# Rescheduling the GLA log-decay step (`lg`, `lnz`, `la`) among the rotary query work on the Scalar and Vector engines

A Trainium2 kernel in raw Bass, reviewed for correctness before it was run.

## The reference

~~~python
import math
import jax, jax.numpy as jnp
from jax import lax
import numpy as np
D_MODEL = 1024
BATCH = 1
SEQ = 256
DEPTH = 1
EPS = 1e-5
ROPE_THETA = 10000.0
GLA_HEADS = 4
GLA_DK = 64
GLA_DV = 128
GLA_GATE_RANK = 16
GLA_GATE_TEMP = 16.0
GLA_CHUNK = 64
GLA_QK = GLA_HEADS * GLA_DK
GLA_V = GLA_HEADS * GLA_DV
DIL_PAIRS = ((128, 1), (512, 4), (2048, 16))
DIL_GROUPS = 3
DIL_HEADS = 4
DIL_HEAD_DIM = 128
DIL_BLOCK = 128
DIL_W = DIL_GROUPS * DIL_HEADS * DIL_HEAD_DIM
DIL_OUT = DIL_HEADS * DIL_HEAD_DIM
N_BRANCHES = 2
MEM_LEN = 256
XATTN_HEADS = 4
XATTN_HEAD_DIM = 128
N_EXPERTS = 32
TOP_K = 4
D_FF = D_MODEL
SWIGLU_ALPHA = 1.702
SWIGLU_LIMIT = 7.0
MOE_BLOCK = 256
IN_SIZES = (GLA_QK, GLA_QK, GLA_V, GLA_V, GLA_GATE_RANK, DIL_W, DIL_W, DIL_W)
D_IN = 2 * GLA_QK + 2 * GLA_V + GLA_GATE_RANK + 3 * DIL_W
kernel_name = "hybrid_gla_dilated_moe_block"
def rms_norm(x, g):
    xf = x.astype(jnp.float32)
    y = xf * lax.rsqrt(jnp.mean(xf * xf, axis=-1, keepdims=True) + EPS)
    return (y * g.astype(jnp.float32)).astype(x.dtype)
def apply_rotary(t, positions):
    half = t.shape[-1] // 2
    inv_freq = ROPE_THETA ** (-jnp.arange(half, dtype=jnp.float32) / half)
    ang = positions.astype(jnp.float32)[..., None] * inv_freq
    ang = ang.reshape(ang.shape[:2] + (1,) * (t.ndim - 3) + (half,))
    cos, sin = jnp.cos(ang), jnp.sin(ang)
    tf = t.astype(jnp.float32)
    t1, t2 = tf[..., :half], tf[..., half:]
    return jnp.concatenate([t1 * cos - t2 * sin, t2 * cos + t1 * sin], axis=-1).astype(t.dtype)
def gla_chunked(q, k, v, log_a):
    B_, S_, H, dk = q.shape
    dv = v.shape[-1]
    n = S_ // GLA_CHUNK
    def chunks(t):
        return t.astype(jnp.float32).reshape(B_, n, GLA_CHUNK, H, t.shape[-1]).transpose(1, 0, 3, 2, 4)
    causal = jnp.tril(jnp.ones((GLA_CHUNK, GLA_CHUNK), dtype=bool))
    def step(state, xs):
        qc, kc, vc, lac = xs
        bcum = jnp.cumsum(lac, axis=2)
        blast = bcum[:, :, -1]
        inter = jnp.einsum('bhck,bhkv->bhcv', qc * jnp.exp(bcum), state)
        diff = bcum[:, :, :, None, :] - bcum[:, :, None, :, :]
        decay = jnp.exp(jnp.where(causal[None, None, :, :, None], diff, -jnp.inf))
        scores = jnp.einsum('bhtsk,bhsk->bhts', qc[:, :, :, None, :] * decay, kc)
        intra = jnp.einsum('bhts,bhsv->bhtv', scores, vc)
        k_dec = kc * jnp.exp(blast[:, :, None, :] - bcum)
        new_state = jnp.exp(blast)[..., None] * state + jnp.einsum('bhsk,bhsv->bhkv', k_dec, vc)
        return new_state, inter + intra
    state0 = jnp.zeros((B_, H, dk, dv), jnp.float32)
    _, o = lax.scan(step, state0, (chunks(q), chunks(k), chunks(v), chunks(log_a)))
    return o.transpose(1, 0, 3, 2, 4).reshape(B_, S_, H, dv)
def dilated_window_attention(q, k, v, window, dilation):
    B_, S_, H, dh = q.shape
    span = window // dilation
    L = S_ // dilation
    nb = -(-L // DIL_BLOCK)
    Lp = nb * DIL_BLOCK
    def to_blocks(t):
        t = t.reshape(B_, L, dilation, H, dh).transpose(0, 2, 1, 3, 4)
        t = jnp.pad(t, ((0, 0), (0, 0), (0, Lp - L), (0, 0), (0, 0)))
        return t.reshape(B_, dilation, nb, DIL_BLOCK, H, dh)
    def with_prev(t):
        prev = jnp.pad(t[:, :, :-1], ((0, 0), (0, 0), (1, 0), (0, 0), (0, 0), (0, 0)))
        return jnp.concatenate([prev, t], axis=3)
    qb = to_blocks(q)
    kc = with_prev(to_blocks(k))
    vc = with_prev(to_blocks(v))
    s = jnp.einsum('bpnqhd,bpnkhd->bpnhqk', qb, kc).astype(jnp.float32)
    qi = jnp.arange(DIL_BLOCK)[:, None] + DIL_BLOCK
    kj = jnp.arange(2 * DIL_BLOCK)[None, :]
    dist = qi - kj
    band = (dist >= 0) & (dist <= span)
    has_prev = (jnp.arange(nb)[:, None, None] > 0) | (kj >= DIL_BLOCK)[None]
    mask = band[None] & has_prev
    s = jnp.where(mask[None, None, :, None], s, -jnp.inf)
    lse = jax.nn.logsumexp(s, axis=-1)
    p = jnp.exp(s - lse[..., None])
    o = jnp.einsum('bpnhqk,bpnkhd->bpnqhd', p.astype(v.dtype), vc)
    o = o.reshape(B_, dilation, Lp, H, dh)[:, :, :L].transpose(0, 2, 1, 3, 4).reshape(B_, S_, H, dh)
    lse = lse.transpose(0, 1, 2, 4, 3).reshape(B_, dilation, Lp, H)[:, :, :L]
    lse = lse.transpose(0, 2, 1, 3).reshape(B_, S_, H)
    return o, lse
def hybrid_mixer(a, positions, w_in, w_gla_a2, b_gla_a2, gla_norm_g, w_branch_gla, w_branch_dil,
                 w_branch_gate, b_branch_gate, w_mix_out):
    B_, S_, _ = a.shape
    proj = a @ w_in
    offs = [int(o) for o in np.cumsum(IN_SIZES)[:-1]]
    q_g, k_g, v_g, r_g, a_lr, q_d, k_d, v_d = jnp.split(proj, offs, axis=-1)
    q_g = q_g.reshape(B_, S_, GLA_HEADS, GLA_DK) * (GLA_DK ** -0.5)
    k_g = k_g.reshape(B_, S_, GLA_HEADS, GLA_DK)
    v_g = v_g.reshape(B_, S_, GLA_HEADS, GLA_DV)
    gate_logit = (a_lr @ w_gla_a2 + b_gla_a2).astype(jnp.float32)
    log_a = (jax.nn.log_sigmoid(gate_logit) / GLA_GATE_TEMP).reshape(B_, S_, GLA_HEADS, GLA_DK)
    o_g = gla_chunked(q_g, k_g, v_g, log_a)
    o_g = o_g * lax.rsqrt(jnp.mean(o_g * o_g, axis=-1, keepdims=True) + EPS)
    o_g = o_g.reshape(B_, S_, GLA_V) * gla_norm_g.astype(jnp.float32)
    o_g = (o_g * jax.nn.silu(r_g.astype(jnp.float32))).astype(a.dtype)
    shp = (B_, S_, DIL_GROUPS, DIL_HEADS, DIL_HEAD_DIM)
    q_d = apply_rotary(q_d.reshape(shp), positions) * (DIL_HEAD_DIM ** -0.5)
    k_d = apply_rotary(k_d.reshape(shp), positions)
    v_d = v_d.reshape(shp)
    outs, lses = [], []
    for g, (window, dilation) in enumerate(DIL_PAIRS):
        o_i, lse_i = dilated_window_attention(q_d[:, :, g], k_d[:, :, g], v_d[:, :, g], window, dilation)
        outs.append(o_i)
        lses.append(lse_i)
    o_all = jnp.stack(outs, axis=2)
    wts = jax.nn.softmax(jnp.stack(lses, axis=2), axis=2)
    o_d = jnp.sum(wts[..., None] * o_all.astype(jnp.float32), axis=2)
    o_d = o_d.reshape(B_, S_, DIL_OUT).astype(a.dtype)
    gates = jax.nn.sigmoid((a @ w_branch_gate + b_branch_gate).astype(jnp.float32))
    g_gla, g_dil = gates[..., :D_MODEL], gates[..., D_MODEL:]
    merged = g_gla * (o_g @ w_branch_gla).astype(jnp.float32) + g_dil * (o_d @ w_branch_dil).astype(jnp.float32)
    return merged.astype(a.dtype) @ w_mix_out
def memory_cross_attention(c, mem, mem_norm_g, w_xq, w_xkv, w_xo):
    B_, S_, _ = c.shape
    q = (c @ w_xq).reshape(B_, S_, XATTN_HEADS, XATTN_HEAD_DIM) * (XATTN_HEAD_DIM ** -0.5)
    kv = (rms_norm(mem, mem_norm_g) @ w_xkv).reshape(B_, MEM_LEN, 2, XATTN_HEADS, XATTN_HEAD_DIM)
    k, v = kv[:, :, 0], kv[:, :, 1]
    s = jnp.einsum('bshd,bmhd->bhsm', q, k).astype(jnp.float32)
    p = jax.nn.softmax(s, axis=-1)
    o = jnp.einsum('bhsm,bmhd->bshd', p.astype(v.dtype), v).reshape(B_, S_, XATTN_HEADS * XATTN_HEAD_DIM)
    return o @ w_xo
def clamped_swiglu(glu, lin):
    glu = jnp.minimum(glu, SWIGLU_LIMIT)
    lin = jnp.clip(lin, -SWIGLU_LIMIT, SWIGLU_LIMIT)
    return glu * jax.nn.sigmoid(SWIGLU_ALPHA * glu) * (lin + 1.0)
def moe_ffn(f, w_router, b_router, w_gate, b_gate, w_up, b_up, w_down, b_down):
    B_, S_, D = f.shape
    M = B_ * S_
    hf = f.reshape(M, D)
    logits = (hf @ w_router).astype(jnp.float32) + b_router.astype(jnp.float32)
    top_logit, top_e = lax.top_k(logits, TOP_K)
    gate = jax.nn.softmax(top_logit, axis=-1)
    P = M * TOP_K
    e_flat = top_e.reshape(P)
    tok_flat = jnp.arange(P, dtype=jnp.int32) // TOP_K
    g_flat = gate.reshape(P)
    order = jnp.argsort(e_flat)
    e_sorted = e_flat[order]
    counts = jnp.bincount(e_flat, length=N_EXPERTS)
    start = jnp.cumsum(counts) - counts
    padded = ((counts + MOE_BLOCK - 1) // MOE_BLOCK) * MOE_BLOCK
    pend = jnp.cumsum(padded)
    pstart = pend - padded
    dest = pstart[e_sorted] + (jnp.arange(P) - start[e_sorted])
    L = (-(-P // MOE_BLOCK) + N_EXPERTS) * MOE_BLOCK
    row_tok = jnp.full((L,), M, jnp.int32).at[dest].set(tok_flat[order])
    row_gate = jnp.zeros((L,), jnp.float32).at[dest].set(g_flat[order])
    n_blocks = L // MOE_BLOCK
    block_e = jnp.minimum(jnp.searchsorted(pend, jnp.arange(n_blocks) * MOE_BLOCK, side='right'),
                          N_EXPERTS - 1)
    h_pad = jnp.concatenate([hf, jnp.zeros((1, D), hf.dtype)], axis=0)
    xs = h_pad[row_tok].reshape(n_blocks, MOE_BLOCK, D)
    def expert_block(args):
        xb, e = args
        glu = xb @ w_gate[e] + b_gate[e]
        lin = xb @ w_up[e] + b_up[e]
        return clamped_swiglu(glu, lin) @ w_down[e] + b_down[e]
    ys = lax.map(expert_block, (xs, block_e)).reshape(L, D).astype(jnp.float32) * row_gate[:, None]
    out = jnp.zeros((M + 1, D), jnp.float32).at[row_tok].add(ys)[:M]
    return out.reshape(B_, S_, D).astype(f.dtype)
def setup_inputs(seed: int = 0) -> dict:
    key = jax.random.key(seed)
    ks = jax.random.split(key, 32)
    D = D_MODEL
    nrm = lambda k, shape, fan_in: jax.random.normal(k, shape, jnp.float32) * (fan_in ** -0.5)
    gain = lambda k, shape: 1.0 + 0.02 * jax.random.normal(k, shape, jnp.float32)
    bias = lambda k, shape, s=0.02: s * jax.random.normal(k, shape, jnp.float32)
    x = jax.random.normal(ks[0], (BATCH, SEQ, D), jnp.float32)
    mem = jax.random.normal(ks[1], (BATCH, MEM_LEN, D), jnp.float32)
    offset = jax.random.randint(ks[2], (BATCH, 1), 0, 1024, dtype=jnp.int32)
    positions = jnp.arange(SEQ, dtype=jnp.int32)[None, :] + offset
    return {
        "x": x,
        "mem": mem,
        "positions": positions,
        "norm1_g": gain(ks[3], (DEPTH, D)),
        "w_in": nrm(ks[4], (DEPTH, D, D_IN), D),
        "w_gla_a2": nrm(ks[5], (DEPTH, GLA_GATE_RANK, GLA_QK), GLA_GATE_RANK),
        "b_gla_a2": bias(ks[6], (DEPTH, GLA_QK), 0.1),
        "gla_norm_g": gain(ks[7], (DEPTH, GLA_V)),
        "w_branch_gla": nrm(ks[8], (DEPTH, GLA_V, D), GLA_V),
        "w_branch_dil": nrm(ks[9], (DEPTH, DIL_OUT, D), DIL_OUT),
        "w_branch_gate": nrm(ks[10], (DEPTH, D, N_BRANCHES * D), D),
        "b_branch_gate": bias(ks[11], (DEPTH, N_BRANCHES * D)),
        "w_mix_out": nrm(ks[12], (DEPTH, D, D), D),
        "norm2_g": gain(ks[13], (DEPTH, D)),
        "mem_norm_g": gain(ks[14], (DEPTH, D)),
        "w_xq": nrm(ks[15], (DEPTH, D, XATTN_HEADS * XATTN_HEAD_DIM), D),
        "w_xkv": nrm(ks[16], (DEPTH, D, 2 * XATTN_HEADS * XATTN_HEAD_DIM), D),
        "w_xo": nrm(ks[17], (DEPTH, XATTN_HEADS * XATTN_HEAD_DIM, D), XATTN_HEADS * XATTN_HEAD_DIM),
        "norm3_g": gain(ks[18], (DEPTH, D)),
        "w_router": nrm(ks[19], (DEPTH, D, N_EXPERTS), D),
        "b_router": bias(ks[20], (DEPTH, N_EXPERTS), 0.01),
        "w_gate": nrm(ks[21], (DEPTH, N_EXPERTS, D, D_FF), D),
        "b_gate": bias(ks[22], (DEPTH, N_EXPERTS, D_FF)),
        "w_up": nrm(ks[23], (DEPTH, N_EXPERTS, D, D_FF), D),
        "b_up": bias(ks[24], (DEPTH, N_EXPERTS, D_FF)),
        "w_down": nrm(ks[25], (DEPTH, N_EXPERTS, D_FF, D), D_FF),
        "b_down": bias(ks[26], (DEPTH, N_EXPERTS, D)),
        "final_norm_g": gain(ks[27], (D,)),
    }
def reference(x, mem, positions, norm1_g, w_in, w_gla_a2, b_gla_a2, gla_norm_g, w_branch_gla,
              w_branch_dil, w_branch_gate, b_branch_gate, w_mix_out, norm2_g, mem_norm_g, w_xq, w_xkv,
              w_xo, norm3_g, w_router, b_router, w_gate, b_gate, w_up, b_up, w_down, b_down,
              final_norm_g):
    h = x
    for l in range(DEPTH):
        a = rms_norm(h, norm1_g[l])
        h = h + hybrid_mixer(a, positions, w_in[l], w_gla_a2[l], b_gla_a2[l], gla_norm_g[l],
                             w_branch_gla[l], w_branch_dil[l], w_branch_gate[l], b_branch_gate[l],
                             w_mix_out[l])
        c = rms_norm(h, norm2_g[l])
        h = h + memory_cross_attention(c, mem, mem_norm_g[l], w_xq[l], w_xkv[l], w_xo[l])
        f = rms_norm(h, norm3_g[l])
        h = h + moe_ffn(f, w_router[l], b_router[l], w_gate[l], b_gate[l], w_up[l], b_up[l],
                        w_down[l], b_down[l])
    return rms_norm(h, final_norm_g)
_drawn_inputs = setup_inputs
def setup_inputs(seed=0):
    import zlib
    import numpy as np
    out = dict(_drawn_inputs(seed))
    spreads = {}
    factors = {'gla_norm_g': 2.854,
     'b_branch_gate': 4.863,
     'norm2_g': 4.011,
     'mem_norm_g': 2.842,
     'b_gate': 6.466,
     'b_up': 22.514,
     'b_down': 24.591,
     'final_norm_g': 30.228,
     'norm3_g': 3.319,
     'b_router': 4.015}
    for name, (base, spread) in spreads.items():
        noise = np.random.default_rng([zlib.crc32(name.encode()), seed]).standard_normal(out[name].shape)
        drawn = base * np.exp(spread * noise) if base else spread * noise
        out[name] = __import__('jax').numpy.asarray(drawn.astype(out[name].dtype))
    for name, factor in factors.items():
        out[name] = (out[name] * factor).astype(out[name].dtype)
    return out
~~~

## The kernel before

This version passed the check below.

Parts that the change does not touch are left out, as marked.

~~~python
from collections import namedtuple
from contextlib import ExitStack
import numpy as np
import concourse.bass as bass
from concourse import mybir
F32 = mybir.dt.float32
F16 = mybir.dt.float16
I32 = mybir.dt.int32
U32 = mybir.dt.uint32
ALU = mybir.AluOpType
ACT = mybir.ActivationFunctionType
AX = mybir.AxisListType.X
P = 128
T = 256
TT = T // P
D = 1024
C = D // P
M = 256
EPS = 1e-5
DK = 64
GH = 4
DH = 128
NG = 3
NH = 4
SUB = 32
NSUB = P // SUB
E = 32
TOPK = 4
SLOTS = 64
EG = 4
GROUPS = E // EG
ROUNDS_AT = GROUPS // 2
ROUNDS = T // SLOTS
LIMIT = 7.0
ALPHA = 1.702
NEG = -1.0e30
FAR = 3.0e38
GLA_SCALE = DK ** -0.5
ATT_SCALE = DH ** -0.5
TWO_PI_HI = 6.28125
TWO_PI_LO = 2 * np.pi - TWO_PI_HI
MAGIC = 12582912.0
UNIT = 2048
NSLOT = 8
WIDE = 2 * UNIT
EARLY = 3
FIRST_SLOT = EARLY + 1
BANKS = 8
WARM = 41
HALVES = ["q_g", "k_g", "v_g0", "v_g1", "r_g0", "r_g1"]
# ... lines 51 to 53 left out
HALF = UNIT
WS = 64.0
FILLS = [f"x_T{i}" for i in range(4)] + ["q_g", "q_g1", "k_g", "alr", "v_g0", "v_g1", "r_g0", "r_g1", "lg"]
# ... lines 57 to 73 left out
SUMS = [f"acc{t}{n}" for t in range(TT) for n in range(2)]
FILLS += SUMS
assert len(set(FILLS)) == len(FILLS)
LAST_FILL = {k: k for k in HALVES if k in FILLS}
LAST_FILL.update({"q_g": "q_g1", "gla0": "bg1", "dil0": "bd1", "gla1": "bg3", "dil1": "bd3", "xv1": "xv11",
                  "xo0": "xo01", "xo1": "xo11"})
_TURNED = [f for f in FILLS if f != "q_g1"]
_N = _TURNED.index("f_T0")
BANK = {f: 4 + SUMS.index(f) if f in SUMS else i % BANKS if i < _N else (i - _N + 2) % 4 for i, f in enumerate(_TURNED)}
BANK["q_g1"] = BANKS - 1
TURN = {f: sum(BANK[e] == BANK[f] for e in FILLS[:i]) for i, f in enumerate(FILLS)}
USES = [sum(BANK[f] == b for f in FILLS) for b in range(BANKS)]
# ... lines 86 to 89 left out
def _program(nc, A, out):
    ctx = ExitStack()
    with ctx:
        def sb(name, shape, dt=F32):
            return ctx.enter_context(nc.sbuf_tensor(name, shape, dt))
        def sem(name):
            return ctx.enter_context(nc.semaphore(name))
# ... lines 97 to 136 left out
        S = region(ring, at + 11264, 2, 9 * P)
        rot = region(ring, at + 11264, 2, 2, T)
        PT = region(ring, at + 13568, 2, NG, 3 * P)
        B = region(ring, at + 13568, 2, T)
# ... lines 141 to 143 left out
        sr = region(ring, 2560, TT, GH * P)
        la = region(ring, 3584, TT, T)
        raw = [region(ring, WIDE + i * HALF, HALF) for i in range(EARLY)]
        cut = [region(ring, WIDE + (EARLY + i) * HALF, HALF).bitcast(F16)
# ... lines 148 to 167 left out
        trig = region(reg_g, 2688, 3, T)
        lnz = region(reg_g, 3456, TT, T)
        gates = region(reg_g, 0, 2 * C, T)
        xP = region(reg_g, 0, NH, TT, M)
# ... lines 172 to 207 left out
        pt = [ctx.enter_context(nc.psum_tensor(f"bank{b}", [P, 512], F32)) for b in range(4)]
        sums = [ctx.enter_context(nc.psum_tensor(f"sums{t}", [P, D], F32)) for t in range(TT)]
# ... lines 210 to 224 left out
        mod_ready, masks_ready = sem("mod_ready"), sem("masks_ready")
        th_r, ln_ready, anchors, gla_exp, gla_qk, go_ss = (sem(n) for n in
            ("th_r", "ln_ready", "anchors", "gla_exp", "gla_qk", "go_ss"))
        s_ready, s_exp, s_prob, merged_sum, merged_ready = (sem(n) for n in
            ("s_ready", "s_exp", "s_prob", "merged_sum", "merged_ready"))
# ... lines 230 to 260 left out
        AHEAD = HALF // 2
        def width(name):
            return 512 if name[:3] in ("gla", "dil") or name[:2] == "xo" else 256
        ORDER = [(0, 0), (1, 0), (0, 1), (1, 1), (2, 0), (2, 1)]
        UPE = len(ORDER)
        EXTRA, SPARE = NSLOT + 1, NSLOT
        FIRST_PIECES = {10: 4, 11: 4, 12: 4, 13: 4, 14: 2, 15: 2}
        LAST_PIECES = {UPE * (EG - 1) + i: n for i, n in enumerate((4, 4, 4, 4, 2, 4))}
# ... lines 269 to 469 left out
                               pattern=[[1, P]], channel_multiplier=-1).then_inc(consts, 1)
            pool.memset(ones[:], 1.0).then_inc(consts, 1)
            pool.memset(kS, 0.0).then_inc(consts, 1)
            pool.iota(iota_s[:], pattern=[[1, SLOTS]], base=1, channel_multiplier=0,
                      allow_small_or_imprecise_dtypes=True).then_inc(consts, 1)
            pool.iota(diff_i, pattern=[[1, P]], base=T, channel_multiplier=-1).then_inc(consts, 1)
            pool.wait_ge(w_low, 4)
            pool.dma_start(bT[:], A["b_gate_up"]).then_inc(ld_route, 16)
            pool.dma_start(memx, A["mem"][0].rearrange("(t p) d -> p t d", p=P)).then_inc(ld_mem, 16)
            pool.dma_start(w_rt[:], A["w_router"]).then_inc(ld_route, 16)
            pool.dma_start(b_rt[:], A["b_router"].to_broadcast([P, E])).then_inc(ld_route, 16)
            pool.dma_start(g3[:], A["norm3_g"]).then_inc(ld_route, 16)
            link(pool.memset(masks[:, 0:2, :], 0.0))
            pool.affine_select(out=masks[:, 0, :], in_=masks[:, 0, :], compare_op=ALU.is_ge, fill=NEG, base=0,
                               pattern=[[1, P]], channel_multiplier=-1).then_inc(masks_ready, 1)
            pool.wait_ge(mod_ready, 1)
            for m in (1, 3, 5):
                pool.affine_select(out=masks[:, m, :], in_=masks[:, m, :], compare_op=ALU.is_ge, fill=NEG,
                                   base=0, pattern=[[-1, P]], channel_multiplier=1).then_inc(masks_ready, 1)
            root(2, 4)
            root(8, 12)
            root(12, 16)
            root(4, 6)
            root(6, 8)
            emptied(pool, "all")
            pool.tensor_scalar(over[:], st[:, 60:61], 0.0, None, ALU.is_gt).then_inc(over_ready, 1)
            pool.wait_ge(first_round.h_full, 2 * (SPARE // UPE) + 2)
            pool.dma_start(b_dn[0:E, :], A["b_down"][0]).then_inc(ld_late, 16)
            pool.dma_start(gfin, A["final_norm_g"].rearrange("(a n) -> a n", a=1).to_broadcast([P, D]))\
                .then_inc(ld_late, 16)
            root(56, 57)
            root(57, 58)
        @block.scalar
        def _(act):
            link = chain(act, act_chain)
            act.dma_start(h[:, 1, :], A["x"][0, P:T, :]).then_inc(ld_x[1], 16)
            act.dma_start(vT[:], A["vecs"]).then_inc(ld_ahead, 16)
            def copy(dst, src):
                return act.activation(dst, src, ACT.Copy)
            def unscaled(dst, src):
                return act.activation(dst, src, ACT.Copy, scale=1 / WS)
            def free_bank(name):
                return free[BANK[name]]
            halves = [0]
            def cut_ahead(name, ahead=2):
                while halves[0] < min(HALVES.index(name) + ahead + 1, len(HALVES)):
                    u = halves[0]
                    halves[0] += 1
                    act.wait_ge(half_ld[u % EARLY], 16 * (u // EARLY + 1))
                    if u >= EARLY:
                        take(act, LAST_FILL[HALVES[u - EARLY]])
                    act.activation(cut[u % EARLY][:, 0, :], raw[u % EARLY], ACT.Copy, scale=WS).then_inc(w_high, 1)
            def high(dst, src, scale):
                act.activation(dst, src, ACT.Copy, scale=scale).then_inc(x_high, 1)
            def high_T(prefix, q, dst, gain):
                b = take(act, f"{prefix}{q}")
                for i in range(2):
                    high(dst[:, 0, 2 * q + i, :], b[:, i * T:(i + 1) * T], gain[:, 2 * q + i:2 * q + i + 1])
            def squares(norm, src, junk, t, part, n):
                act.activation(junk[:, t, part * n:(part + 1) * n], src[:, t, part * n:(part + 1) * n], ACT.Square,
                               accum_out=ssq[:, norm, t, part:part + 1]).then_inc(norm_ss, 1)
            act.wait_ge(ld_x[0], 16)
            squares(0, h, xn, 0, 0, D)
            act.wait_ge(ld_ahead, 32)
            act.activation(cut[0][:, 0, 0:AHEAD], raw[0][:, 0:AHEAD], ACT.Copy, scale=WS).then_inc(ahead_act, 1)
            halves[0] = 1
            act.wait_ge(half_ld[0], 16)
            act.activation(cut[0][:, 0, AHEAD:], raw[0][:, AHEAD:], ACT.Copy, scale=WS).then_inc(w_high, 1)
            act.wait_ge(ahead_dve, 1)
            for q in range(4):
                high_T("x_T", q, aT, vT[:, 0:8])
            cut_ahead("q_g")
            act.wait_ge(ld_small, 16 * 4)
            act.activation(w_alr16[:, 0], w_alr, ACT.Copy, scale=WS).then_inc(alr_cut, 1)
            for i in range(2):
                b = take(act, ("q_g", "q_g1")[i])
                unscaled(qg[:, i, :], b[:, 0:T]).then_inc(free_bank(("q_g", "q_g1")[i]), 1)
            cut_ahead("v_g0")
            for name, dst in (("k_g", kg),):
                cut_ahead(name)
                b = take(act, name)
                unscaled(dst.rearrange("p a b -> p (a b)"), b[:]).then_inc(free_bank(name), 1)
            b = take(act, "alr")
            act.wait_ge(consts, 7)
            act.activation(alr, b[:, 0:T], ACT.Copy, scale=1 / WS).then_inc(free_bank("alr"), 1)
            def two_tiles(b):
                return b[:].rearrange("p (t n) -> p t n", t=TT)
            for a in range(2):
                cut_ahead(f"v_g{a}")
                b = take(act, f"v_g{a}")
                unscaled(vg[:, :, a * 256:(a + 1) * 256], two_tiles(b)).then_inc(free_bank(f"v_g{a}"), 1)
            for a in range(2):
                cut_ahead(f"r_g{a}")
                b = take(act, f"r_g{a}")
                act.activation(sr[:, :, a * 256:(a + 1) * 256], two_tiles(b), ACT.Tanh, scale=0.5 / WS)\
                    .then_inc(th_r, 1)
            cut_ahead("q_d00")
            for i in range(2):
                act.wait_ge(trig_in, i + 1)
                act.activation(cs[:, i, :], trig[:, 2, :], ACT.Sin).then_inc(trig_out, 1)
            b = take(act, "lg")
            link(act.activation(lnz.rearrange("p a b -> p (a b)"), b[:], ACT.Abs))
            link(act.activation(lnz, lnz, ACT.Exp, scale=-1.0))
            act.activation(lnz, lnz, ACT.Ln, bias=1.0).then_inc(ln_ready, 1)
            for g in range(NG):
                for a in range(2):
                    cut_ahead(f"q_d{g}{a}")
            b = take(act, "cum")
            copy(B.rearrange("p a b -> p (a b)"), b[:]).then_inc(free_bank("cum"), 1)
            act.wait_ge(anchors, 1)
            act.wait_ge(mod_ready, 1)
            for fc in range(2):
                for t in range(TT):
                    if not (fc and t):
                        cut_ahead(f"k_d{fc}{t}")
                    for i in range(NSUB):
                        a0 = t * P + i * SUB
                        act.activation(qS[:, fc, a0:a0 + SUB], B[:, fc, a0:a0 + SUB], ACT.Exp,
                                       bias=st[:, 16 + fc * 8 + t * 4 + i:17 + fc * 8 + t * 4 + i])
                        act.activation(kS[:, fc, t, i, 0:(i + 1) * SUB], B[:, fc, t * P:t * P + (i + 1) * SUB],
                                       ACT.Exp, scale=-1.0, bias=B[:, fc, a0 + SUB // 2:a0 + SUB // 2 + 1])
                act.activation(kX[:, fc, :], B[:, fc, 0:P], ACT.Exp, scale=-1.0, bias=B[:, fc, P - 1:P])
            act.activation(qX, B[:, :, P:T], ACT.Exp).then_inc(gla_exp, 1)
            act.wait_ge(ld_mem, 16)
            for t, name in enumerate(("k_d11", "k_d20")):
                cut_ahead(name)
                squares(1, memx, xn, t, 0, D)
            cut_ahead("k_d21")
            for g in range(NG):
                for a in range(2):
                    cut_ahead(f"v_d{g}{a}")
                    b = take(act, f"v_d{g}{a}")
                    o = g * 512 + a * 256
                    unscaled(vd[:, :, o:o + 256], two_tiles(b)).then_inc(free_bank(f"v_d{g}{a}"), 1)
                if g == 1:
                    for q in range(4):
                        high_T("m_T", q, memT, vT[:, 8:16])
            for t in range(TT):
                b = take(act, f"go{t}")
                for hd in range(GH):
                    act.activation(og[:, t, hd * P:(hd + 1) * P], b[:, hd * P:(hd + 1) * P], ACT.Square,
                                   accum_out=st[:, 8 + t * 4 + hd:9 + t * 4 + hd]).then_inc(go_ss, 1)
            def softmax_exp(hd):
                act.wait_ge(s_ready, hd + 1)
                for t, (c0, c1) in enumerate(((0, 3 * P), (3 * P, 9 * P))):
                    act.activation(S[:, hd % 2, c0:c1], S[:, hd % 2, c0:c1], ACT.Exp, scale=ATT_SCALE,
                                   bias=st[:, 36 + 2 * (hd % 2) + t:37 + 2 * (hd % 2) + t],
                                   accum_out=st[:, 40 + 2 * (hd % 2) + t:41 + 2 * (hd % 2) + t]).then_inc(s_exp, 1)
            def probs_T(hd):
                for g in range(2):
                    b = take(act, f"pt{hd}{g}")
                    copy(PT[:, hd % 2, g, :], b[:, 0:3 * P]).then_inc(free_bank(f"pt{hd}{g}"), 1)
            def branch_gates(q):
                cut_ahead(f"eg{q}")
                b = take(act, f"eg{q}")
                for i in range(2):
                    c = 2 * q + i
                    ins = act.activation(gates[:, c, :], b[:, i * T:(i + 1) * T], ACT.Tanh, scale=0.5 / WS,
                                         bias=vT[:, 28 + c:29 + c])
                ins.then_inc(free_bank(f"eg{q}"), 1)
            def out_T(a):
                b = take(act, f"pv{a}")
                high(odT[:, 0, 2 * a:2 * a + 2, :].rearrange("p a b -> p (a b)"), b[:], 1.0)
            def heads(a):
                for hd in (2 * a, 2 * a + 1):
                    softmax_exp(hd)
                if a == 0:
                    for q in range(2):
                        high_T("gt", q, ogT, vT[:, 24:28])
                for q in (2 * a, 2 * a + 1):
                    branch_gates(q)
            heads(0)
            probs_T(0)
            probs_T(1)
            heads(1)
            out_T(0)
            probs_T(2)
            probs_T(3)
            branch_gates(4)
            out_T(1)
            for q in range(5, 8):
                branch_gates(q)
            def x_keys(a):
                cut_ahead(f"xk{a}")
                b = take(act, f"xk{a}")
                unscaled(xk[:, 2 * a:2 * a + 2, :].rearrange("p a b -> p (a b)"), b[:])\
                    .then_inc(free_bank(f"xk{a}"), 1)
            x_keys(0)
            for q in range(4):
                if q % 2 == 0:
                    cut_ahead(f"dil{q // 2}")
                act.wait_ge(merged_sum, q + 1)
                high(mergedT[:, 0, 2 * q:2 * q + 2, :].rearrange("p a b -> p (a b)"),
                     gates[:, 2 * q:2 * q + 2, :].rearrange("p a b -> p (a b)"), 0.5 / WS)
            x_keys(1)
            for q in range(4):
                cut_ahead(f"mix{q}")
                emptied(act, f"mix{q}")
                for t in range(TT):
                    squares(2, h, xn, t, q, 256)
            cut_ahead("xv0")
# ... lines 671 to 781 left out
                act.dma_start(out[0, t * P:(t + 1) * P, 0:512], o).then_inc(stored, 16)
        LINKS = 3 * 2 * EG
        @block.vector
        def _(dve):
            link = chain(dve, dve_chain)
            roots = [0]
            def rsqrt_mean(dst, src, n):
                dve.tensor_scalar(dst, src, 1.0 / n, EPS, ALU.mult, ALU.add).then_inc(root_asked, 1)
                roots[0] += 1
                dve.wait_ge(root_done, roots[0])
            def free_bank(name):
                return free[BANK[name]]
            squared, halves, highs = [0], [0], [0]
            def cut_ahead(name, ahead=2):
                while halves[0] < min(HALVES.index(name) + ahead + 1, len(HALVES)):
                    u = halves[0]
                    halves[0] += 1
                    dve.wait_ge(w_high, u + 1)
                    dve.scalar_tensor_tensor(cut[u % EARLY][:, 1, :], raw[u % EARLY], WS, cut[u % EARLY][:, 0, :],
                                             ALU.mult, ALU.subtract).then_inc(w_low, 1)
            def low(dst, src, scale, hi):
                highs[0] += 1
                dve.wait_ge(x_high, highs[0])
                return dve.scalar_tensor_tensor(dst, src, scale, hi, ALU.mult, ALU.subtract)
            def low_T(prefix, q, dst, gain):
                b = take(dve, f"{prefix}{q}")
                highs[0] += 1
                for i in range(2):
                    c = 2 * q + i
                    highs[0] -= i
                    ins = low(dst[:, 1, c, :], b[:, i * T:(i + 1) * T], gain[:, c:c + 1], dst[:, 0, c, :])
                ins.then_inc(free_bank(f"{prefix}{q}"), 1)
            def normed(norm, nparts, src, dst, at):
                squared[0] += TT * nparts
                dve.wait_ge(norm_ss, squared[0])
                if nparts == 1:
                    rsqrt_mean(st[:, at:at + 2], ssq[:, norm, :, 0], D)
                else:
                    link(dve.reduce_sum(st[:, at:at + 2], ssq[:, norm, :, 0:nparts], AX))
                    rsqrt_mean(st[:, at:at + 2], st[:, at:at + 2], D)
                for t in range(TT):
                    dve.tensor_scalar(dst(t), src(t), st[:, at + t:at + t + 1], None, ALU.mult)\
                        .then_inc(norm_xn, 1)
            dve.wait_ge(consts, 1)
            dve.reduce_sum(fold[:], ident[:].rearrange("p (j e) -> p e j", j=4), AX)
            dve.wait_ge(ld_x[1], 16)
            link(dve.tensor_tensor_reduce(out=xn[:, 1, :], in0=h[:, 1, :], in1=h[:, 1, :], scale=1.0, scalar=0.0,
                                          op0=ALU.mult, op1=ALU.add, accum_out=ssq[:, 0, 1, 0:1]))
            squared[0] = 1
            dve.wait_ge(norm_ss, 1)
            dve.tensor_scalar(st[:, 0:2], ssq[:, 0, :, 0], 1.0 / D, EPS, ALU.mult, ALU.add).then_inc(root_asked, 1)
            roots[0] += 1
            dve.wait_ge(ld_ahead, 32)
            dve.tensor_scalar(vT[:, 24:28], vT[:, 24:28], 0.5 / WS, None, ALU.mult)
            dve.tensor_scalar(vT[:, 28:44], vT[:, 28:44], 0.5, None, ALU.mult).then_inc(ahead_dve, 1)
            dve.wait_ge(root_done, 1)
            for t in range(TT):
                dve.tensor_scalar(xn[:, t, :], h[:, t, :], st[:, t:t + 1], None, ALU.mult).then_inc(norm_xn, 1)
            dve.wait_ge(ahead_dve, 1)
            def ahead_cut(o, n, high_done, at, done):
                dve.wait_ge(high_done, at)
                dve.scalar_tensor_tensor(cut[0][:, 1, o:n], raw[0][:, o:n], WS, cut[0][:, 0, o:n], ALU.mult,
                                         ALU.subtract).then_inc(done, 1)
            halves[0] = 1
            ahead_cut(0, AHEAD, ahead_act, 1, ahead_dve)
            for q in range(4):
                low_T("x_T", q, aT, vT[:, 0:8])
            ahead_cut(AHEAD, HALF, w_high, 1, w_low)
            cut_ahead("q_g")
            dve.wait_ge(alr_cut, 1)
            dve.scalar_tensor_tensor(w_alr16[:, 1], w_alr, WS, w_alr16[:, 0], ALU.mult, ALU.subtract)\
                .then_inc(alr_cut, 1)
            cut_ahead("k_g")
            cut_ahead("v_g0")
            for a in range(2):
                cut_ahead(f"v_g{a}")
            for a in range(2):
                cut_ahead(f"r_g{a}")
                b = take(dve, f"r_g{a}")
                dve.wait_ge(th_r, a + 1)
                v = sr[:, :, a * 256:(a + 1) * 256]
                dve.scalar_tensor_tensor(v, v, 1.0, b[:].rearrange("p (t n) -> p t n", t=TT), ALU.add, ALU.mult)\
                    .then_inc(free_bank(f"r_g{a}"), 1)
            cut_ahead("q_d00")
            dve.wait_ge(ld_small, 16 * 4)
            link(dve.tensor_copy(trig[:, 1, :], pos_i))
            link(dve.tensor_scalar(trig[:, 0, :], trig[:, 1, :], invf, None, ALU.mult))
            for i, phase in enumerate((np.pi / 2, 0.0)):
                link(dve.tensor_scalar(trig[:, 1, :], trig[:, 0, :], float(0.5 / np.pi), float(phase * 0.5 / np.pi),
                                       ALU.mult, ALU.add))
                link(dve.tensor_scalar(trig[:, 1, :], trig[:, 1, :], MAGIC, None, ALU.add))
                link(dve.tensor_scalar(trig[:, 1, :], trig[:, 1, :], -MAGIC, None, ALU.add))
                if i:
                    dve.wait_ge(trig_out, 1)
                link(dve.scalar_tensor_tensor(trig[:, 2, :], trig[:, 1, :], -TWO_PI_HI, trig[:, 0, :],
                                              ALU.mult, ALU.add))
                link(dve.scalar_tensor_tensor(trig[:, 2, :], trig[:, 1, :], -float(TWO_PI_LO), trig[:, 2, :],
                                              ALU.mult, ALU.add))
                link(dve.tensor_scalar(trig[:, 2, :], trig[:, 2, :], float(phase), 3.1415925, ALU.add, ALU.min))
                dve.tensor_scalar(trig[:, 2, :], trig[:, 2, :], -3.1415925, None, ALU.max).then_inc(trig_in, 1)
            b = take(dve, "lg")
            dve.wait_ge(ln_ready, 1)
            dve.scalar_tensor_tensor(la.rearrange("p a b -> p (a b)"), b[:], 0.0,
                                     lnz.rearrange("p a b -> p (a b)"), ALU.min, ALU.subtract)\
                .then_inc(free_bank("lg"), 1)
            def rotary(name, dst, before):
                if before:
                    emptied(dve, before)
                cut_ahead(name)
                b = take(dve, name)
                ps = b[:].rearrange("p (a b) -> p a b", a=2)
                dve.tensor_tensor(rot[:, 0], ps, mid(cs[:, 0, :], 2), ALU.mult)
                link(dve.tensor_tensor(rot[:, 1], ps, mid(cs[:, 1, :], 2), ALU.mult))
                dve.tensor_tensor(dst[:, 0, :], rot[:, 0, 0, :], rot[:, 1, 1, :], ALU.subtract)
                dve.tensor_tensor(dst[:, 1, :], rot[:, 0, 1, :], rot[:, 1, 0, :], ALU.add)\
                    .then_inc(free_bank(name), 1)
            dve.wait_ge(trig_out, 2)
            link(dve.tensor_scalar(cs, cs, 1 / WS, None, ALU.mult))
            before = None
            for g in range(NG):
                for a in range(2):
                    rotary(f"q_d{g}{a}", qr[:, 2 * g + a], before)
                    before = f"q_d{g}{a}"
                if g == 0:
                    dve.wait_ge(consts, 7)
                    dve.wait_ge(masks_ready, 1)
                    for m, d in ((2, 4), (4, 16)):
                        link(dve.tensor_scalar(mod_i, diff_i, d - 1, None, ALU.bitwise_and))
                        link(dve.tensor_copy(mod_f, mod_i))
                        link(dve.tensor_scalar(mod_f, mod_f, 0.0, -NEG, ALU.is_equal, ALU.mult))
                        link(dve.tensor_scalar(masks[:, m, :], mod_f, NEG, None, ALU.add))
                        ins = dve.tensor_copy(masks[:, m + 1, :], masks[:, m, :])
                    ins.then_inc(mod_ready, 1)
            emptied(dve, "cum")
            dve.tensor_scalar(st[:, 16:32].rearrange("p (f i) -> p f i", f=2),
                              B[:, :, SUB // 2::SUB], -1.0, None, ALU.mult).then_inc(anchors, 1)
            def rotary_keys(g, before):
                for a in range(2):
                    rotary(f"k_d{g}{a}", kr[:, 2 * g + a], before)
                    before = f"k_d{g}{a}"
                return before
            before = rotary_keys(0, before)
            before = rotary_keys(1, before)
            dve.wait_ge(gla_exp, 1)
            emptied(dve, "q_g")
            emptied(dve, "q_g1")
            emptied(dve, "k_g")
            dve.scalar_tensor_tensor(qS, qS, 16 * GLA_SCALE, qg, ALU.mult, ALU.mult)
            dve.scalar_tensor_tensor(qX, qX, GLA_SCALE, qg[:, :, P:T], ALU.mult, ALU.mult)
            dve.tensor_tensor(kX, kX, kg[:, :, 0:P], ALU.mult)
            for t in range(TT):
                for i in range(NSUB):
                    n = (i + 1) * SUB
                    ins = dve.tensor_tensor(kS[:, :, t, i, 0:n], kS[:, :, t, i, 0:n], kg[:, :, t * P:t * P + n],
                                            ALU.mult)
            ins.then_inc(gla_qk, 1)
            rotary_keys(2, before)
            normed(1, 1, lambda t: memx[:, t, :], lambda t: memx[:, t, :], 2)
            for hd in range(GH):
                if hd % 2 == 0:
                    cut_ahead(f"v_d{hd // 2}0")
                    cut_ahead(f"v_d{hd // 2}1")
                b = take(dve, f"gs{hd}")
                dve.tensor_tensor(scT[:, hd, 0:2 * P].rearrange("p (a b) -> p a b", a=2),
                                  b[:, 0:2 * P].rearrange("p (a b) -> p a b", a=2), mid(tri16[:], 2), ALU.mult)
                dve.tensor_copy(scT[:, hd, 2 * P:3 * P], b[:, 2 * P:3 * P]).then_inc(free_bank(f"gs{hd}"), 1)
            for q in range(4):
                low_T("m_T", q, memT, vT[:, 8:16])
            for a in range(2):
                cut_ahead(f"v_d2{a}")
            for t in range(TT):
                dve.wait_ge(go_ss, 4 * t + 4)
                rsqrt_mean(st[:, 8 + 4 * t:12 + 4 * t], st[:, 8 + 4 * t:12 + 4 * t], P)
                b = pt[BANK[f"go{t}"]]
                for hd in range(GH):
                    sl = slice(hd * P, (hd + 1) * P)
                    ins = dve.scalar_tensor_tensor(og[:, t, sl], b[:, sl], st[:, 8 + 4 * t + hd:9 + 4 * t + hd],
                                                   sr[:, t, sl], ALU.mult, ALU.mult)
                ins.then_inc(free_bank(f"go{t}"), 1)
            maskf = masks[:].rearrange("p m s -> p (m s)")
            def scores(hd):
                i = hd % 2
                m = 32 + 12 * i
                dve.wait_ge(masks_ready, 4)
                b = take(dve, f"s{hd}0")
                dve.tensor_tensor_reduce(out=S[:, i, 0:3 * P].rearrange("p (g s) -> p g s", g=NG),
                                         in0=b[:, 0:3 * P].rearrange("p (g s) -> p g s", g=NG),
                                         in1=masks[:, 1::2, :], scale=1.0, scalar=-3e38, op0=ALU.add, op1=ALU.max,
                                         accum_out=st[:, m:m + 1]).then_inc(free_bank(f"s{hd}0"), 1)
                b = take(dve, f"s{hd}1a")
                dve.tensor_tensor_reduce(out=S[:, i, 3 * P:7 * P], in0=b[:], in1=maskf[:, 0:4 * P], scale=1.0,
                                         scalar=-3e38, op0=ALU.add, op1=ALU.max, accum_out=st[:, m + 1:m + 2])\
                    .then_inc(free_bank(f"s{hd}1a"), 1)
                b = take(dve, f"s{hd}1b")
                dve.tensor_tensor_reduce(out=S[:, i, 7 * P:9 * P], in0=b[:, 0:2 * P], in1=maskf[:, 4 * P:6 * P],
                                         scale=1.0, scalar=-3e38, op0=ALU.add, op1=ALU.max,
                                         accum_out=st[:, m + 2:m + 3]).then_inc(free_bank(f"s{hd}1b"), 1)
                emptied(dve, f"s{hd}1b")
                link(dve.tensor_tensor(st[:, m + 1:m + 2], st[:, m + 1:m + 2], st[:, m + 2:m + 3], ALU.max))
                dve.tensor_scalar(st[:, 36 + 2 * i:38 + 2 * i], st[:, m:m + 2], -ATT_SCALE, None, ALU.mult)\
                    .then_inc(s_ready, 1)
            def probs(hd):
                i = hd % 2
                dve.wait_ge(s_exp, 2 * hd + 2)
                link(dve.reciprocal(st[:, 40 + 2 * i:42 + 2 * i], st[:, 40 + 2 * i:42 + 2 * i]))
                dve.tensor_scalar(S[:, i, 0:3 * P], S[:, i, 0:3 * P], st[:, 40 + 2 * i:41 + 2 * i], None, ALU.mult)
                dve.tensor_scalar(S[:, i, 3 * P:9 * P], S[:, i, 3 * P:9 * P], st[:, 41 + 2 * i:42 + 2 * i], None,
                                  ALU.mult).then_inc(s_prob, 1)
            def probs_T(hd):
                b = take(dve, f"pt{hd}2")
                dve.tensor_copy(PT[:, hd % 2, 2, :], b[:, 0:3 * P]).then_inc(free_bank(f"pt{hd}2"), 1)
            def out_low(name, dst, a):
                b = take(dve, name)
                low(dst[:, 1, 2 * a:2 * a + 2, :].rearrange("p a b -> p (a b)"), b[:], 1.0,
                    dst[:, 0, 2 * a:2 * a + 2, :].rearrange("p a b -> p (a b)")).then_inc(free_bank(name), 1)
            def heads(a):
                for hd in (2 * a, 2 * a + 1):
                    scores(hd)
                if a == 0:
                    for q in range(2):
                        low_T("gt", q, ogT, vT[:, 24:28])
                for hd in (2 * a, 2 * a + 1):
                    probs(hd)
                for q in (2 * a, 2 * a + 1):
                    cut_ahead(f"eg{q}")
            heads(0)
            probs_T(0)
            probs_T(1)
            heads(1)
            out_low("pv0", odT, 0)
            probs_T(2)
            probs_T(3)
            cut_ahead("eg4")
            out_low("pv1", odT, 1)
# ... lines 1016 to 1091 left out
            def f_low_part(part, t):
# ... lines 1093 to 1095 left out
                dve.scalar_tensor_tensor(f16[:, 1, t, cc], hh[:, cc], st[:, 6 + t:7 + t], f16[:, 0, t, cc],
                                         ALU.mult, ALU.subtract).then_inc(f_low, 1)
            b = take(dve, "rt")
            dve.tensor_copy(rtp, b[:, 0:T]).then_inc(free_bank("rt"), 1)
# ... lines 1100 to 1137 left out
            def body(n, k, z, first, last):
# ... lines 1139 to 1163 left out
                for j in range(EG):
# ... lines 1165 to 1168 left out
                    for i in range(2):
# ... lines 1170 to 1179 left out
                        link2(dve.tensor_tensor(g_sb, up[:, 0], bias[0], ALU.add))
                        dve.tensor_scalar(g_sb, g_sb, LIMIT, None, ALU.min)\
                            .then_inc(z.g_ready, 1)
                        link2(dve.tensor_tensor(l_sb, up[:, 1], bias[1], ALU.add))
                        link2(dve.tensor_scalar(l_sb, l_sb, LIMIT, -LIMIT, ALU.min, ALU.max))
                        dve.scalar_tensor_tensor(l_sb, l_sb, 1.0, g_sb,
                                                 ALU.add, ALU.mult).then_inc(z.lin_chain, 1)
# ... lines 1187 to 1219 left out
        def _(pe):
# ... lines 1221 to 1232 left out
            PASSES = ((0, 0), (0, 1), (1, 0))
# ... lines 1234 to 1315 left out
            for k in ("v_g0", "v_g1", "r_g0", "r_g1"):
                token_major(k, weights(k), aT, C, (0, 1), 256)
            b = fill("lg")
            pe.wait_ge(ld_small, 16 * 4)
            emptied(pe, "alr")
            for t in range(TT):
                mm(b[:, t * T:(t + 1) * T], alr[:, t * P:(t + 1) * P], w2, start=True, stop=False)
                ins = mm(b[:, t * T:(t + 1) * T], ones[0:1, :], w2[0:1, :], start=False, stop=True)
            filled(ins, "lg")
            def rotary_halves(name):
                pe.wait_ge(w_low, HALVES.index(name) + 1)
# ... lines 1327 to 1337 left out
            b = fill("cum")
            emptied(pe, "lg")
            for fc in range(2):
                for t in range(TT):
                    ins = mm(b[:, fc * T + t * P:fc * T + (t + 1) * P], la[:, t, fc * P:(fc + 1) * P], tri16[:],
                             start=True, stop=True)
            filled(ins, "cum")
# ... lines 1345 to 1676 left out
_INS = ['x', 'mem', 'positions', 'vecs', 'w_dense', 'w_alr', 'w_gla_a2', 'norm3_g', 'w_router', 'b_router', 'w_gate_up',
# ... lines 1678 to 1708 left out
def kernel(**inputs):
# ... lines 1710 to 1734 left out
    for name in _INS:
        a = np.ascontiguousarray(inputs[name])
        arrays[f"in_{name}"] = a
        A[name] = nc.dram_tensor(f"in_{name}", a.shape, mybir.dt.from_np(a.dtype), kind="ExternalInput").ap()
    out = nc.dram_tensor("out_0", (1, T, D), F32, kind="ExternalOutput").ap()
# ... lines 1740 to 1743 left out
~~~

## The change

The change moves the gate log-sigmoid later on both engines so that the dilated query projections are not held up by it. The Scalar engine first cuts two more weight halves with `cut_ahead("q_d10")` and only then evaluates Abs, Exp and Ln for `lg`. The Vector engine starts the rotary work as soon as the trig tables are ready and forms `la` among the query groups, so it no longer waits on `ln_ready` before the first rotary. The Tensor engine still reads `la` for `cum` after `lg` has been emptied.

~~~diff
--- before.py
+++ after.py
@@ -566,8 +566,9 @@
             cut_ahead("q_d00")
             for i in range(2):
                 act.wait_ge(trig_in, i + 1)
                 act.activation(cs[:, i, :], trig[:, 2, :], ACT.Sin).then_inc(trig_out, 1)
+            cut_ahead("q_d10")
             b = take(act, "lg")
             link(act.activation(lnz.rearrange("p a b -> p (a b)"), b[:], ACT.Abs))
             link(act.activation(lnz, lnz, ACT.Exp, scale=-1.0))
             act.activation(lnz, lnz, ACT.Ln, bias=1.0).then_inc(ln_ready, 1)
@@ -878,13 +879,8 @@
                 link(dve.scalar_tensor_tensor(trig[:, 2, :], trig[:, 1, :], -float(TWO_PI_LO), trig[:, 2, :],
                                               ALU.mult, ALU.add))
                 link(dve.tensor_scalar(trig[:, 2, :], trig[:, 2, :], float(phase), 3.1415925, ALU.add, ALU.min))
                 dve.tensor_scalar(trig[:, 2, :], trig[:, 2, :], -3.1415925, None, ALU.max).then_inc(trig_in, 1)
-            b = take(dve, "lg")
-            dve.wait_ge(ln_ready, 1)
-            dve.scalar_tensor_tensor(la.rearrange("p a b -> p (a b)"), b[:], 0.0,
-                                     lnz.rearrange("p a b -> p (a b)"), ALU.min, ALU.subtract)\
-                .then_inc(free_bank("lg"), 1)
             def rotary(name, dst, before):
                 if before:
                     emptied(dve, before)
                 cut_ahead(name)
@@ -911,8 +907,13 @@
                         link(dve.tensor_scalar(mod_f, mod_f, 0.0, -NEG, ALU.is_equal, ALU.mult))
                         link(dve.tensor_scalar(masks[:, m, :], mod_f, NEG, None, ALU.add))
                         ins = dve.tensor_copy(masks[:, m + 1, :], masks[:, m, :])
                     ins.then_inc(mod_ready, 1)
+                b = take(dve, "lg")
+                dve.wait_ge(ln_ready, 1)
+                dve.scalar_tensor_tensor(la.rearrange("p a b -> p (a b)"), b[:], 0.0,
+                                         lnz.rearrange("p a b -> p (a b)"), ALU.min, ALU.subtract)\
+                    .then_inc(free_bank("lg"), 1)
             emptied(dve, "cum")
             dve.tensor_scalar(st[:, 16:32].rearrange("p (f i) -> p f i", f=2),
                               B[:, :, SUB // 2::SUB], -1.0, None, ALU.mult).then_inc(anchors, 1)
             def rotary_keys(g, before):
~~~

## The check

The check is the build for the chip, then a run in the instruction-level simulator with its race detector on. The run must end, and the outputs must be finite and agree with the reference within bounds. The ways it can end:

A. it passes
B. a data race: two accesses to the same memory (SBUF, PSUM or DRAM) that nothing orders, a PSUM bank conflict among them
C. a semaphore race: a wait that different increments can meet, or an increment or clear that is not ordered with a wait and can change what the wait sees
D. deadlock or hang: instructions wait on each other for ever, whether the build finds the cycle, the simulator stops, or the run times out
E. NaN or inf turns up in an output or on the way
F. wrong values: finite, but they differ from the reference by more than the check allows
G. a read of memory that was never written or still holds another tile's data, or an access out of bounds
H. the build refuses the kernel: no space, an operand or instruction that the hardware rules do not allow, or a check of the builder such as low-precision accumulation
I. the chip stops the program with an error

## The review, before the run

**Placement of the moved block (least trusted).** The new lines starting `b = take(dve, "lg")` sit at 16 spaces. `ins.then_inc(mod_ready, 1)` is at 20 spaces, inside `if g == 0:`. The block is therefore in the body of `for g in range(NG)`, outside the `if`, and is emitted three times. Before the change it was emitted once.

**Increments of the `lg` bank.** `lg` is entry 11 of `_TURNED`, so its bank is 3. `x_T3` used bank 3 first, so `TURN["lg"]` is 1 and `emptied(pe, "lg")` needs a count of 2. `x_T3` gives 1, and the three trips give 2, 3 and 4. The Tensor engine is released after the first trip. Trips two and three pass at once, because the full count of `lg` and `ln_ready` are already met.

**`la`: DVE writes, PE reads.** The PE's wait for it is `emptied(pe, "lg")` ahead of the `cum` matmuls on `la[:, t, ...]`.
- That wait orders the first write before the read and says nothing about the other two.
- Trip three comes after the rotary of `q_d21`, which waits for the PE to fill `q_d21`. The visible `cum` fill follows `rotary_halves`, and nothing on the DVE side waits for `cum` before the third write.
- `emptied(dve, "cum")` comes after the loop.
- The PE can therefore read `la` while DVE runs the four `q_d21` rotary operations, and DVE then rewrites it. That is an unordered write after read.
- Trip two is also unordered. The last DVE signal the PE needs for `q_d21` is `w_low`, raised by `cut_ahead("q_d11")`, before trip two.

Identical values would not remove the conflict for a race detector.

**PSUM bank 3.** If the hidden fills run six `q_d`, then `cum`, then `k_d00`, the next user of bank 3 is `k_d00` (index 19).
- Its fill needs a free count of 2, which trip one already gave.
- Its `w_low` is raised by `cut_ahead` inside the last query rotaries.
- The PE may then write bank 3 while trip three reads `b[:]`.
- The two extra counts also let later fills of bank 3 start before their readers finish. This is a second race and a possible source of wrong values.

**ACT reorder, checked for deadlock.** With the visible halves followed by the six `q_d`, `q_d10` is index 8, so `cut_ahead("q_d10")` goes up to index 10.
- Indices 9 and 10 wait for the fills `q_d00` and `q_d01`. Those need `w_low` up to 8, and DVE reaches 9 in `cut_ahead("q_d00")`.
- The banks of those two fills are 4 and 5, freed by ACT from `q_g` and `k_g`.
- DVE's `cut_ahead("q_d01")` needs `w_high` 10, which ACT now raises before it blocks on `lg`. No cycle appears, and the added ACT call is needed and sound.

**Masks.** Pool raises the first `masks_ready` before it waits on `mod_ready`, so the g = 0 mask work cannot block the first `lg` trip.

**SBUF overlaps.** `trig` spans 2688 to 3456 and `lnz` spans 3456 to 3968 in `reg_g`, so they are disjoint. In `ring`, `sr` ends at 3584 and `la` ends at 4096, where `raw` begins. These are safe.

**Numerics, shapes, build.** The formula, operands and dtypes are unchanged, and `lnz` is written before `ln_ready`. Nothing new should be refused by the build. Over-counting releases waits early, so a hang is unlikely to come first.

**Semaphore race.** The three increments come from one engine in order, and the first `lg` waits are monotone. A later user of bank 3 freed by ACT could mix increments, but the `la` conflict occurs earlier.

Chances: A 4%, B 76%, C 9%, D 3%, E 1%, F 5%, G 1%, H 1%, I 0%.

Forecast: B.

## The result

The version failed with a data race.

~~~text
RaceCondition: Single-core race (core 0)
READ(ring) without proper synchronization with prior op WRITE(ring) which is DVE instruction #77, but this READ is only synchronized with DVE instructions through #72.
Prior Instruction I-1738 : DVE TensorScalarPtr wait:S[ln_ready]>=1 out=[dt.float32@ring_set+3584:[[32768, 128], [1, 512]]] in=[dt.float32@bank3_set:[[512, 128], [1, 512]], 0, dt.float32@reg_g_set+3456:[[4096, 128], [1, 512]]] op0=AluOpType.min reverse0=False op1=AluOpType.subtract reverse1=False apply_transpose=False is_tensor_scalar_addr=False is_scalar_tensor_tensor=True is_tensor_tensor_scan=False negate_second_output=False  update:S[free3]++1
Current Instruction I-4136 :  PE Matmult wait:S[free3]>=2 out=[dt.float32@bank2_set:[[512, 128], [1, 128]]] in=[dt.float32@tri16_set:[[128, 128], [1, 128]], dt.float32@ring_set+3584:[[32768, 128], [1, 128]]] start_tensor_calc=True stop_tensor_calc=True tile_size=(128, 128) tile_position=(0, 0) 
~~~

## The repair

A later version passed the same check. Against the failing version:

~~~diff
--- before.py
+++ after.py
@@ -902,23 +902,23 @@
                     dve.wait_ge(consts, 7)
                     dve.wait_ge(masks_ready, 1)
                     for m, d in ((2, 4), (4, 16)):
                         link(dve.tensor_scalar(mod_i, diff_i, d - 1, None, ALU.bitwise_and))
                         link(dve.tensor_copy(mod_f, mod_i))
                         link(dve.tensor_scalar(mod_f, mod_f, 0.0, -NEG, ALU.is_equal, ALU.mult))
                         link(dve.tensor_scalar(masks[:, m, :], mod_f, NEG, None, ALU.add))
                         ins = dve.tensor_copy(masks[:, m + 1, :], masks[:, m, :])
                     ins.then_inc(mod_ready, 1)
-                b = take(dve, "lg")
-                dve.wait_ge(ln_ready, 1)
-                dve.scalar_tensor_tensor(la.rearrange("p a b -> p (a b)"), b[:], 0.0,
-                                         lnz.rearrange("p a b -> p (a b)"), ALU.min, ALU.subtract)\
-                    .then_inc(free_bank("lg"), 1)
+                    b = take(dve, "lg")
+                    dve.wait_ge(ln_ready, 1)
+                    dve.scalar_tensor_tensor(la.rearrange("p a b -> p (a b)"), b[:], 0.0,
+                                             lnz.rearrange("p a b -> p (a b)"), ALU.min, ALU.subtract)\
+                        .then_inc(free_bank("lg"), 1)
             emptied(dve, "cum")
             dve.tensor_scalar(st[:, 16:32].rearrange("p (f i) -> p f i", f=2),
                               B[:, :, SUB // 2::SUB], -1.0, None, ALU.mult).then_inc(anchors, 1)
             def rotary_keys(g, before):
                 for a in range(2):
                     rotary(f"k_d{g}{a}", kr[:, 2 * g + a], before)
                     before = f"k_d{g}{a}"
                 return before
             before = rotary_keys(0, before)
~~~

## Why

The moved block begins `b = take(dve, "lg")` at the indentation of the `if g == 0:` line, not of its body. It therefore belongs to `for g in range(NG)`, and with `NG = 3` it is emitted three times instead of once. Each trip writes `la` again and raises `free_bank("lg")` again.

The PE's wait for `la` is a count on that semaphore. In `_TURNED`, `lg` is entry 11, so its bank is 3, after `x_T3` in the same bank. `low_T` raises the first count of `free3` for `x_T3`, and the first `lg` trip raises the second. The PE's `emptied(pe, "lg")` is the printed `wait:S[free3]>=2`. It is met after the first trip and says nothing of the later two.

The tool names DVE instruction #77 as the write and #72 as the last DVE instruction the PE is ordered behind. This count takes the left-out `HALVES` to go on with the six `q_d` names in order. The last `w_low` the PE needs before `cum` is then the one for `q_d21`, index 11. DVE raises it in the `q_d11` rotary, where `cut_ahead` runs two halves ahead.

After that cut come the four rotary operations of `q_d11`, then the `lg` block of the second trip. That is five instructions, the distance from #72 to #77.

Counting every printed DVE compute instruction from one gives 65, 76 and 87 for the three `lg` writes and 71 for that cut. Both are one below the tool's numbers, and no other trip is near. So #77 is the second trip's write. What adds the one is not shown.

In the run, DVE wrote `ring` at 3584 a second time. Then the PE's `cum` matmul into bank 2 read the same place, with nothing between #72 and #77 to tell it that the write was done. The output in `bank2_set` agrees with six fills between `lg` and `cum`.

The repair indents the five lines by four spaces, into `if g == 0:`. The block then runs once, after the mask work and the increment of `mod_ready`. There is one write of `la`, one increment for `lg`, and `free3>=2` can only mean that this write has finished. That cures the ordering and does not merely quiet the checker. It also takes away the two surplus counts on bank 3. The later version passed with nothing else changed.

The repair keeps the Scalar engine's added `cut_ahead("q_d10")` and the move past the rotary of `q_d00` and `q_d01`. Neither was the fault.

The evidence does not show what else the extra trips would have broken, because the check stopped at the first race. By the bank arithmetic, and if the left-out part of `FILLS` puts `k_d00` straight after `cum`, `k_d00` is the next fill in bank 3. The third trip could read that bank while the PE refills it, and fills after that could start before their readers were done (not run).

## On a chip

It could do harm, though no chip run is shown. By the code, the raced second write most likely stores the bytes already in `la`, but the surplus `free3` counts could let later fills of bank 3 overwrite data not yet read. The third trip's read of bank 3 could also meet a PE write, which the Trainium skill's "PSUM — Partial Sum Buffer" page says raises an error and mostly returns wrong data to the reader.

## The review in hindsight

The review named the fault and the letter. The deciding step was reading the indentation ("outside the `if`") and then counting `free3`: the PE needs 2, and the trips give 2, 3 and 4. It also found the PE's last signal, `w_low` from `cut_ahead("q_d11")`, and said that trip two is unordered for that reason; the tool's #72 and #77 match it.

One difference and one small flaw remain. It gave trip three the main place, as a "write after read"; by the code that is unordered too, but the tool reported the read of `cum` following the second write. The flaw is that it called the added Scalar engine call "needed and sound". "Needed" was not established: by the printed lines ACT's `lg` block waits on no other engine than the PE, for its fill of `lg`, so without the call DVE would merely wait longer for `w_high`.

## What to carry to other kernels

When a block moves into or beside a loop, check which body its indentation puts it in and count how often it is emitted. A consumer that waits for a fixed semaphore count is ordered behind the first producer that reaches the count, not behind repeats of it. A repeated block that also frees a bank raises surplus counts, so check every later wait on that semaphore as well.
